# A change to a kernel

A Trainium2 kernel in raw Bass. Each change is traced through the code before it is run; then its result is given, and at the end why.

## The inputs

From the reference program:

~~~python
D_MODEL = 1024
BATCH = 1
SEQ = 256
DEPTH = 2
POOL_GROUPS = 4
POOL_GROUP_DIM = 64
POOL_WINDOWS = (2, 4, 8, 16)
POOL_DIM = POOL_GROUPS * POOL_GROUP_DIM
ATT_HEADS = 8
HEAD_DIM = 64
ATT_DIM = ATT_HEADS * HEAD_DIM
MOBA_BLOCK = 256
MOBA_TOPK = 3
MOBA_Q_CHUNK = 64
ROPE_THETA = 10000.0
SGU_GROUPS = 4
SGU_GROUP_DIM = 64
SGU_DIM = SGU_GROUPS * SGU_GROUP_DIM
SGU_CHUNK = 128
CONV_DIM = 256
CONV_WIDTH = 31
N_BRANCH = 4
FF_DIM = -(-8 * D_MODEL // (3 * 256)) * 256
IN_DIM = POOL_DIM + 3 * ATT_DIM + 2 * SGU_DIM + 2 * CONV_DIM
EPS = 1e-6
NEG = -1e30
kernel_name = 'hybrid_pool_moba_sgu_conv_gated_block'
_drawn_inputs = setup_inputs
def setup_inputs(seed: int = 0) -> dict:
    key = jax.random.key(seed)
    ks = jax.random.split(key, 32)
    L, D = DEPTH, D_MODEL
    def nrm(k, shape, scale):
        return jax.random.normal(k, shape, jnp.float32) * scale
    x = nrm(ks[0], (BATCH, SEQ, D), 1.0)
    positions = (jax.random.randint(ks[1], (BATCH, 1), 0, 1024) + jnp.arange(SEQ)[None, :]).astype(jnp.int32)
    return {
        'x': x,
        'positions': positions,
        'norm_mix_g': 1.0 + nrm(ks[2], (L, D), 0.05),
        'w_in': nrm(ks[3], (L, D, IN_DIM), D ** -0.5),
        'w_gate': nrm(ks[4], (L, D, N_BRANCH * D), D ** -0.5),
        'b_gate': nrm(ks[5], (L, N_BRANCH * D), 0.1),
        'pool_w': nrm(ks[6], (L, POOL_GROUPS, POOL_GROUP_DIM, POOL_GROUP_DIM), POOL_GROUP_DIM ** -0.5),
        'pool_scale': 1.0 + nrm(ks[7], (L, POOL_DIM), 0.1),
        'sgu_norm_g': 1.0 + nrm(ks[8], (L, SGU_DIM), 0.05),
        'sgu_norm_b': nrm(ks[9], (L, SGU_DIM), 0.02),
        'sgu_w': nrm(ks[10], (L, SGU_GROUPS, SGU_CHUNK, SGU_CHUNK), SGU_CHUNK ** -0.5),
        'sgu_b': 1.0 + nrm(ks[11], (L, SGU_GROUPS, SGU_CHUNK), 0.1),
        'conv_w': nrm(ks[12], (L, CONV_WIDTH, CONV_DIM), CONV_WIDTH ** -0.5),
        'conv_b': nrm(ks[13], (L, CONV_DIM), 0.02),
        'conv_norm_g': 1.0 + nrm(ks[14], (L, CONV_DIM), 0.05),
        'conv_norm_b': nrm(ks[15], (L, CONV_DIM), 0.02),
        'w_proj_a': nrm(ks[16], (L, POOL_DIM, D), POOL_DIM ** -0.5),
        'w_proj_b': nrm(ks[17], (L, ATT_DIM, D), ATT_DIM ** -0.5),
        'w_proj_c': nrm(ks[18], (L, SGU_DIM, D), SGU_DIM ** -0.5),
        'w_proj_d': nrm(ks[19], (L, CONV_DIM, D), CONV_DIM ** -0.5),
        'w_o': nrm(ks[20], (L, D, D), D ** -0.5),
        'norm_ffn_g': 1.0 + nrm(ks[21], (L, D), 0.05),
        'w_ffn_in': nrm(ks[22], (L, D, 2 * FF_DIM), D ** -0.5),
        'w_ffn_out': nrm(ks[23], (L, FF_DIM, D), FF_DIM ** -0.5),
        'final_norm_g': 1.0 + nrm(ks[24], (D,), 0.05),
    }
def setup_inputs(seed=0):
    import zlib
    import numpy as np
    out = dict(_drawn_inputs(seed))
    spreads = {}
    factors = {'sgu_norm_g': 3.877,
     'sgu_norm_b': 8.0,
     'conv_b': 3.351,
     'conv_norm_b': 6.914,
     'conv_norm_g': 3.013}
    for name, (base, spread) in spreads.items():
        noise = np.random.default_rng([zlib.crc32(name.encode()), seed]).standard_normal(out[name].shape)
        drawn = base * np.exp(spread * noise) if base else spread * noise
        out[name] = __import__('jax').numpy.asarray(drawn.astype(out[name].dtype))
    for name, factor in factors.items():
        out[name] = (out[name] * factor).astype(out[name].dtype)
    return out
~~~

## The kernel

This version passes the check below. Parts that the changes do not touch are left out, as marked.

~~~python
from contextlib import ExitStack
import numpy as np
import concourse.bass as bass
from concourse import mybir
ALU = mybir.AluOpType
ACT = mybir.ActivationFunctionType
AX = mybir.AxisListType
F32 = mybir.dt.float32
F32R = mybir.dt.float32r
BF16 = mybir.dt.bfloat16
I32 = mybir.dt.int32
P = 128
# ... lines 13 to 15 left out
HEAD_DIM = 64
ROPE_THETA = 10000.0
PAD = 16
RING = 3
UC = 256
W_IN_UNITS = (("q", 256), ("q", 512), ("k", 768), ("k", 1024), ("sgu_v", 2048), ("glu_gate", 2560),
# ... lines 22 to 65 left out
def build(nc, T, out, inv_freq, inv_count):
    L, D, IN_DIM = T["w_in"].shape
    S = T["x"].shape[1]
    FF = T["w_ffn_out"].shape[1]
    KT = D // P
# ... lines 71 to 75 left out
    with ExitStack() as ctx:
        def sb(name, shape, dt=F32):
            return ctx.enter_context(nc.sbuf_tensor(name, shape, dt))
        def sem(name):
            return ctx.enter_context(nc.semaphore(name))
        raw = [sb(f"raw{s}", [P, 8 * UC]) for s in range(RING)]
        w_hi = [sb(f"w_hi{s}", [P, 8 * UC], F32R) for s in range(RING)]
        w_lo = [sb(f"w_lo{s}", [P, 8 * UC], F32R) for s in range(RING)]
        x_res = sb("x_res", [P, KT, S])
        sq = sb("sq", [P, KT, S])
        act2 = sb("act2", [P, KT, 2, S], F32R)
        act_hi, act_lo = act2[:, :, 0, :], act2[:, :, 1, :]
# ... lines 88 to 121 left out
        gain_rows = sb("gain_rows", [2 * L * KT, P])
        gains = sb("gains", [P, 2 * L * KT])
# ... lines 124 to 131 left out
        ident = sb("ident", [P, P])
        ones = sb("ones", [P, P])
        zeros = sb("zeros", [P, P], BF16)
# ... lines 135 to 138 left out
        ifreq = sb("ifreq", [P, 1])
# ... lines 140 to 150 left out
        banks = ctx.enter_context(nc.psum_tensor("bank", [P, 8, 512], F32))
        bank = [banks[:, b, :] for b in range(8)]
        raw_full = [sem(f"raw_full{s}") for s in range(RING)]
        raw_claimed = sem("raw_claimed")
        swap_claimed = sem("swap_claimed")
        hi_ready = [sem(f"hi_ready{s}") for s in range(RING)]
        lo_ready = [sem(f"lo_ready{s}") for s in range(RING)]
# ... lines 158 to 163 stand in the diff
        diag_ready = sem("diag_ready")
        rms_done = sem("rms_done")
        angles_ready = sem("angles_ready")
# ... lines 167 to 173 left out
        ydp_done = sem("ydp_done")
# ... lines 175 to 181 left out
        act_hi_ready = sem("act_hi_ready")
        act_lo_ready = sem("act_lo_ready")
# ... lines 184 to 217 left out
        gain_in = sem("gain_in")
        gains_ready = sem("gains_ready")
        pos_in = sem("pos_in")
# ... lines 221 to 233 stand in the diff
            return t[:, :].rearrange("p (k n) -> p k n", n=D)
        def low(b):
            return bank[b][:, :].rearrange("p (f s) -> p f s", f=2)
# ... lines 237 to 243 left out
        pos_i = gates[:, 8, :].bitcast(I32)
# ... lines 245 to 247 left out
        def _(sp):
            def load(l, slot, use, src, n=UC):
                sp.wait_ge(lo_ready[slot], l * USES + use + 1)
                sp.sem_inc(raw_claimed, 1)
                sp.dma_start(raw[slot][:, :].rearrange("p (k n) -> p k n", n=n), src)\
                    .then_inc(raw_full[slot], 16)
            def swap(l, i):
                sp.wait_ge(bank_free[i], free_at(l, i, f"unit{i}", True))
                sp.sem_inc(swap_claimed, 1)
                src = qk[:, 2 * i:2 * i + 2, :]
                for half in range(2):
                    for head in range(2):
                        a, b = 64 * head + 32 * half, 64 * head + 32 * (1 - half)
                        sp.dma_start(swapped[a:a + 32, 2 * i:2 * i + 2, :], src[b:b + 32, :, :])\
                            .then_inc(swap_in[i], 16)
            def cols(w, l, c0):
                return w[l].rearrange("(k p) n -> p k n", p=P)[:, :, c0:c0 + UC]
            def down(l, r0):
                return T["w_ffn_out"][l].rearrange("(j k p) n -> j p k n", p=P, k=2)[r0]
            def ffn_load(l, kind, j, slot, use):
                if kind == "G":
                    load(l, slot, use, T["w_ffn_in"][l].rearrange("(k p) (h j n) -> h j p k n", p=P, h=2, n=UC)[0, j])
                elif kind == "U":
# ... lines 271 to 279 stand in the diff
                        src = T["w_in"][l].rearrange("(h k p) n -> h p k n", p=P, h=2)
                        load(l, slot, use, src[u - 7, :, :, 1280:1792], n=512)
                    elif u < U_GATE:
                        load(l, slot, use, cols(T["w_in"], l, W_IN_UNITS[u][1]))
                    elif gate_of(u):
                        branch, dp = gate_of(u)
                        load(l, slot, use, cols(T["w_gate"], l, branch * D + dp * UC))
                    elif u in (U_PROJ_A, U_PROJ_C, U_PROJ_D):
                        w = T["w_proj_" + {U_PROJ_A: "a", U_PROJ_C: "c", U_PROJ_D: "d"}[u]]
                        load(l, slot, use, w[l].rearrange("(k p) n -> p k n", p=P), n=D)
                    elif u < U_WO:
                        load(l, slot, use, T["w_proj_b"][l].rearrange("(j k p) n -> j p k n", p=P, k=2)[u - U_PROJ_B],
                             n=D)
                    else:
                        load(l, slot, use, cols(T["w_o"], l, (u - U_WO) * UC))
                ffn_load(l, "G", 0, U_FFN % RING, U_FFN // RING)
                ffn_load(l, "U", 0, (U_FFN + 1) % RING, (U_FFN + 1) // RING)
                with sp.Fori(0, FF_ITERS) as it:
                    for c in range(6):
                        ffn_load(l, "GUO"[c % 3], it * 2 + c // 3 + (c % 3 != 2),
                                 (U_LOOP + c) % RING, it * 2 + (U_LOOP + c) // RING)
                for u in range(U_TAIL, UNITS):
                    c = u - U_TAIL
# ... lines 303 to 309 stand in the diff
                    cs = slice(512 * half, 512 * half + 512)
                    sp.wait_ge(ready, count)
                    sp.dma_start(out[0].rearrange("(t p) d -> t p d", p=P)[t, :, cs], o_nat[:, t, cs])\
                        .then_inc(out_done, 16)
            sp.wait_ge(out_done, 16 * 2 * TT)
        @block.gpsimd
        def _(pool):
            nc.gpsimd.memset(ident[:, :], 0.0).then_inc(pre_const, 1)
            pool.wait_ge(pre_const, 1)
            nc.gpsimd.affine_select(out=ident[:, :], in_=ident[:, :], compare_op=ALU.not_equal, fill=1.0,
                                    base=0, pattern=[[-1, P]], channel_multiplier=1).then_inc(pre_const, 1)
            nc.gpsimd.memset(ones[:, :], 1.0).then_inc(pre_const, 1)
            nc.gpsimd.memset(causal[:, :], 0.0)
            nc.gpsimd.memset(zeros[:, :], 0.0)
            nc.gpsimd.memset(conv_h[:, :, :], 0.0)
            nc.gpsimd.memset(pool_w[:, :, :], 0.0)
            nc.gpsimd.memset(xa[:, :, 0:PAD], 0.0).then_inc(pre_const, 1)
            pool.wait_ge(pre_const, 4)
            nc.gpsimd.tensor_copy(ident16[:, :], ident[:, :])
            nc.gpsimd.affine_select(out=causal[:, :], in_=causal[:, :], compare_op=ALU.is_ge, fill=NEG,
                                    base=0, pattern=[[-1, P]], channel_multiplier=1).then_inc(pre_const, 1)
# ... lines 331 to 338 left out
            magic = 1.5 * 2.0 ** 23
            c1 = 6.28125
# ... lines 341 to 346 stand in the diff
            chain(G.tensor_scalar(turns[:, 1, :], ang[:, 0, :], 1.0 / (2 * np.pi), 0.25, ALU.mult, ALU.add))
            chain(G.tensor_scalar(turns, turns, magic, None, ALU.add))
            chain(G.tensor_scalar(turns, turns, magic, None, ALU.subtract))
            before = ang.to_broadcast([P, 2, S])
            for c in (c1, c2, c3):
                chain(G.tensor_scalar(prod, turns, -c, None, ALU.mult))
# ... lines 353 to 378 left out
            for l in range(L):
# ... lines 380 to 387 left out
                pool.dma_start(ws_nat[:, :, :], T["sgu_w"][l].rearrange("g t s -> t g s")).then_inc(mats_in, 16)
                pool.dma_start(ln_g[:, :], T["sgu_norm_g"][l].partition_broadcast(P)).then_inc(mats_in, 16)
                pool.dma_start(ln_b[:, :], T["sgu_norm_b"][l].partition_broadcast(P)).then_inc(mats_in, 16)
                for g in range(4):
# ... lines 392 to 394 left out
                    pool.dma_start(pool_w[half, g // 2, half], T["pool_w"][l, g]).then_inc(mats_in, 16)
# ... lines 396 to 407 left out
                for g, total in enumerate((s2[:, 0], s4[:, 0], s8, s16)):
                    half = slice(64 * (g % 2), 64 * (g % 2) + 64)
                    link(l, nc.gpsimd.tensor_tensor(pooled[half, g // 2, :], total[half, PAD:E],
                                                    icnt[half, g // 2, :], ALU.mult))
                nc.gpsimd.tensor_tensor(pooled[:, :, :], pooled[:, :, :], xa[:, :, PAD:E], ALU.subtract)\
# ... lines 413 to 416 left out
                nc.gpsimd.tensor_tensor(conv_a[:, 1, :], conv_a[:, 1, :], par[:, cb:cb + 1].to_broadcast([P, S]),
# ... lines 418 to 422 left out
                    m = gates[:, 2 * dp:2 * dp + 2, :].rearrange("p f s -> p (f s)")
                    nc.gpsimd.tensor_tensor(m, m, mtmp[:, i % 2, :], ALU.add).then_inc(madd_done, 1)
# ... lines 425 to 444 stand in the diff
            def split(l, slot, use):
                act.wait_ge(raw_full[slot], (l * USES + use + 1) * 16)
# ... lines 447 to 460 stand in the diff
                b, what = (6, "R1") if n == 0 else (7, "R2")
                act.wait_ge(rms_done, l * 2 + (n + 1))
                copy(rms_b[:, 0, :], bank[b][:, 0:S]).then_inc(bank_free[b], 1)
            def unit_done(l, u):
                act.wait_ge(w_used[u % RING], l * USES + (u // RING + 2))
            def evac(l, u):
                b = u % 4
                if u < 4:
                    unit_done(l, u)
                    copy(qk[:, 2 * u:2 * u + 2, :], low(b)).then_inc(bank_free[b], 1)
                elif u == 4:
                    unit_done(l, u)
                    act.wait_ge(diag_ready, l * 2 + 1)
                    for t in range(TT):
                        last = nc.scalar.activation(zv[:, t, :], low(b)[:, t, :], ACT.Gelu_apprx_tanh,
                                                    scale=rms_t[:, t:t + 1])
# ... lines 477 to 482 left out
                elif u == 5:
                    act.wait_ge(bank_free[b], free_at(l, b, "unit5", True))
                    nc.scalar.activation(glu_t[:, :, :], glu_t[:, :, :], ACT.Tanh, scale=0.5).then_inc(glu_ready, 1)
# ... lines 486 to 488 left out
                elif gate_of(u):
                    branch, dp = gate_of(u)
                    act.wait_ge(bank_free[b], free_at(l, b, f"unit{u}", True))
                    for f in range(2):
                        k = branch * KT + 2 * dp + f
                        last = nc.scalar.activation(gates[:, k, :], gates[:, k, :], ACT.Tanh, scale=0.5,
                                                    bias=half_bg[:, k:k + 1])
                    last.then_inc(gate_ready, 1)
                    if branch == 3:
                        for i in (2, 3) if dp == 3 else (dp - 1,) if dp else ():
                            act.wait_ge(merged_ready, l * 4 + i + 1)
                            copy(y_hi[:, 2 * i:2 * i + 2, :], gates[:, 2 * i:2 * i + 2, :]).then_inc(act_hi_ready, 1)
# ... lines 501 to 507 stand in the diff
                if u == 4:
                    act.wait_ge(par_done, l + 1)
                    copy(par[:, :], bank[6][:, 0:N_ROWS])
                    r0, k = ROWS["b_gate"]
                    nc.scalar.activation(half_bg[:, :], bank[6][:, r0:r0 + k], ACT.Copy, scale=0.5)\
# ... lines 513 to 516 left out
                if u == 7:
                    act.wait_ge(wst_done, l + 1)
                    copy(wsT[:, :, :], bank[6][:, :].rearrange("p (g s) -> p g s", g=4)).then_inc(bank_free[6], 1)
# ... lines 520 to 528 left out
                if u - 1 in ATT:
                    hp = ATT.index(u - 1)
                    act.wait_ge(rden_ready, l * HP + hp + 1)
                    for i in range(2):
                        for q, (a, b) in enumerate(((0, P), (P, 3 * P))):
                            c = 2 * q + i
                            last = nc.scalar.activation(probs[:, i, a:b], probs[:, i, a:b], ACT.Copy,
                                                        scale=rden[:, c:c + 1])
                    last.then_inc(probs_ready, 1)
                if u - 2 in ATT:
                    hp = ATT.index(u - 2)
                    for i in range(2):
                        act.wait_ge(pt_done, l * 2 * HP + 2 * hp + i + 1)
                        copy(probsT[:, i, :], bank[6 + i][:, 0:3 * P]).then_inc(bank_free[6 + i], 1)
                if u - 3 in ATT:
                    hp = ATT.index(u - 3)
                    act.wait_ge(pv_done, l * HP + hp + 1)
                    copy(y_hi[:, 2 + hp, :], bank[6][:, 0:S]).then_inc(yhi_ready, 1)
                if u == 14:
                    act.wait_ge(yc_ready, l + 1)
                    copy(y_hi[:, 6:8, :], yc_f).then_inc(yhi_ready, 1)
                if u == 16:
                    act.wait_ge(pool_done, l + 1)
                    for f in range(2):
                        c = ROWS["pool_scale"][0] + f
                        last = nc.scalar.activation(ya_f[:, f, :], bank[7][:, f * S:(f + 1) * S], ACT.Copy,
                                                    scale=par[:, c:c + 1])
# ... lines 556 to 562 stand in the diff
                        last = nc.scalar.activation(yd_f[:, f, :], bank[5][:, f * S:(f + 1) * S], ACT.Identity,
                                                    scale=par[:, cg:cg + 1], bias=par[:, cb:cb + 1])
# ... lines 565 to 571 stand in the diff
                    square(l, 1, u - U_WO)
            def ffn_corr(l, slot, use, j, up, first=False):
                if not first:
# ... lines 575 to 577 left out
                copy(o[:, 0, :], c[:, 0, :])
                act.wait_ge(w_used[slot], l * USES + (use + 2))
                copy(o[:, 1, :], c[:, 1, :]).then_inc(corr_copied, 1)
            def ffn_silu(l, j):
                act.wait_ge(ffg_ready, l * FF_STEPS + (j + 1))
                nc.scalar.activation(ff_g, ff_g, ACT.Silu).then_inc(silu_done, 1)
# ... lines 584 to 600 stand in the diff
                        split(l, (u + 3) % RING, (u + 3) // RING)
                    evac(l, u)
                    misc(l, u)
                    if urgent:
                        split(l, (u + 3) % RING, (u + 3) // RING)
                ffn_corr(l, U_FFN % RING, U_FFN // RING, 0, False, True)
                split(l, (U_FFN + 3) % RING, (U_FFN + 3) // RING)
# ... lines 608 to 611 left out
                def ffn_unit(l, base_u, use0, it, c):
                    ahead = c + 2
                    split(l, (base_u + ahead) % RING, use0 + ((base_u + ahead) // RING - base_u // RING))
# ... lines 615 to 626 left out
            for n, h in enumerate((0, 2, 1, 3)):
                act.wait_ge(pre_pe, 2 + n)
# ... lines 629 to 631 left out
            for h in (0, 2):
                o = o_nat[:, h // 2, 0:512]
                nc.scalar.activation(o, o, ACT.Copy, scale=st[:, 2 + h // 2:3 + h // 2]).then_inc(pre_act, 1)
        @block.tensor
        def _(pe):
# ... lines 637 to 640 left out
            def weights(l, slot, use):
                pe.wait_ge(lo_ready[slot], l * USES + use + 2)
            def bank_wait(l, b, what):
                pe.wait_ge(bank_free[b], free_at(l, b, what))
            def unit(l, slot, b, a_hi=act_hi, a_lo=act_lo):
# ... lines 646 to 651 left out
                last.then_inc(w_used[slot], 1)
            def unit_pair(slot, b, i, a_hi=act_hi, a_lo=act_lo):
                hi, lo = kview(w_hi[slot]), kview(w_lo[slot])
                for f in range(2):
                    fs = slice(f * P, f * P + P)
                    for k in (2 * i, 2 * i + 1):
                        last = mm3(low(b)[:, f, :], hi[:, k, fs], lo[:, k, fs], a_hi[:, k, :], a_lo[:, k, :],
                                   k == 0 and f == 0, k == KT - 1, skip=True)
                return last
            def unit_early(slot, b, ready):
                for i in range(KT // 2):
                    pe.wait_ge(act_lo_ready, ready + (i + 1))
                    last = unit_pair(slot, b, i)
                last.then_inc(w_used[slot], 1)
            def unit_natural(slot, b):
# ... lines 667 to 674 left out
                last.then_inc(w_used[slot], 1)
            def unit_v(slot, half):
# ... lines 677 to 684 left out
                last.then_inc(w_used[slot], 1)
# ... lines 686 to 693 left out
            def unit_rows(slot, b0, hi_in, lo_in, first, last_k, done=None, order=range(4), free=None):
# ... lines 695 to 705 left out
                last.then_inc(w_used[slot], 1)
# ... lines 707 to 721 left out
            def misc(l, u):
# ... lines 723 to 792 left out
                if u == 21:
                    bank_wait(l, 5, "cT1")
                    pe.wait_ge(conv_tap, l * CW + CW)
                    pe.wait_ge(conv_tap2, l * (CW + 1) + (CW + 1))
                    for t in range(TT):
                        for f in range(2):
# ... lines 799 to 805 stand in the diff
                        for f in range(2):
                            last = nc.tensor.transpose(bank[5][:, f * S + t * P:f * S + (t + 1) * P],
                                                       conv_n[:, t, f * P:(f + 1) * P], ident[:, :])
                    last.then_inc(ct2_done, 1)
            def ffn_in(l, slot, use, b, j):
                weights(l, slot, use)
                pe.wait_ge(bank_free[b], l * len(BANKS[b]) + (j + (FFN_FROM[b] + 1)))
                ffn_half(slot, b, 0, range(KT)).then_inc(half_done, 1)
                ffn_half(slot, b, 1, range(KT)).then_inc(w_used[slot], 1)
            def ffn_out(l, slot, use, even, j, last_unit=False):
                weights(l, slot, use)
                pe.wait_ge(fflo_ready, l * FF_STEPS + (j + 1))
                e = 0 if even else 1
                unit_rows(slot, 4, [ff_hi[:, e, k, :] for k in range(2)], [ff_lo[:, e, k, :] for k in range(2)],
                          False, last_unit, done=ydp_done if last_unit else None)
            def proj(l, u):
                which, k0, b0, ready = {U_PROJ_A: ("A", 0, 0, 1), U_PROJ_C: ("C", 6, 4, 1), U_PROJ_B: ("B", 2, 0, 2),
                                        U_PROJ_B + 1: ("B", 4, 0, 2), U_PROJ_D: ("D", 8, 4, 3)}[u]
                pe.wait_ge(ylo_ready, l * 3 + ready)
                first, complete = u != U_PROJ_B + 1, u != U_PROJ_B
# ... lines 826 to 847 stand in the diff
                            bank_wait(l, V_BANK[t], f"unit{7 + t}")
                    elif u != 8 and (u < U_PROJ_A or u >= U_GATE_D):
                        bank_wait(l, u % 4, f"unit{u}")
                    if u == 0:
                        unit_early(u % RING, u % 4, l * 12)
                    elif u < N_IN and W_IN_UNITS[u][0] in ("v0", "v1"):
                        unit_v(u % RING, u - 7)
                    elif u < N_IN and W_IN_UNITS[u][0] == "sgu_v":
# ... lines 856 to 860 left out
                    misc(l, u)
                for i in range(2):
# ... lines 863 to 865 left out
                    for k in range(2):
                        if i == 0:
                            pe.wait_ge(act_lo_ready, l * 12 + (4 + k + 1))
                        unit_pair(u % RING, i, k, y_hi, y_lo)
                for k in (2, 3):
                    pe.wait_ge(act_lo_ready, l * 12 + (4 + k + 1))
                    for i in range(2):
                        slot = (U_WO + i) % RING
                        last = unit_pair(slot, i, k, y_hi, y_lo)
                        if k == 3:
                            last.then_inc(w_used[slot], 1)
                for i in (2, 3):
                    u = U_WO + i
                    weights(l, u % RING, u // RING)
# ... lines 880 to 886 stand in the diff
                    if i == 3:
                        norm_stat(l, 1)
                    for f in range(2):
                        last = ffn_half(slot, 0, f, (2 * i, 2 * i + 1))
                        if f == 0 and i == 3:
# ... lines 892 to 898 stand in the diff
                ffn_half(slot, 2, 1, range(KT)).then_inc(w_used[slot], 1)
                for b in range(4, 8):
                    pe.wait_ge(bank_free[b], free_at(l, b, {4: "stat2", 7: "R2"}.get(b, "D"), True))
                    nc.tensor.matmul(bank[b][:, 0:1], zeros[:, 0:P], zeros[:, 0:1], start=True, stop=False,
# ... lines 903 to 911 left out
                ffn_pair(l, U_TAIL, U_TAIL // RING, FF_ITERS)
                u = UNITS - 1
# ... lines 914 to 920 stand in the diff
                                               ident[:, :])
                last.then_inc(pre_pe, 1)
        @block.vector
        def _(dve):
            dve.sem_inc(lo_ready[0], 1)
# ... lines 926 to 938 left out
            def rsqrt(l, o, v, tmp, bits):
                link(l, V.tensor_scalar(bits, v.bitcast(I32), 1, None, ALU.logical_shift_right))
                link(l, V.tensor_scalar(v, v, -0.5, None, ALU.mult))
                link(l, V.tensor_scalar(o.bitcast(I32), bits, -1.0, float(0x5F3759DF), ALU.mult, ALU.add))
                for _ in range(3):
                    link(l, V.tensor_tensor(tmp, o, o, ALU.mult))
                    link(l, V.tensor_tensor(tmp, tmp, v, ALU.mult))
                    link(l, V.scalar_tensor_tensor(o, tmp, 1.5, o, ALU.add, ALU.mult))
            def split(l, slot, use):
                dve.wait_ge(hi_ready[slot], l * USES + use + 1)
                V.tensor_tensor(w_lo[slot][:, :], raw[slot][:, :], w_hi[slot][:, :].bitcast(F32), ALU.subtract)\
                    .then_inc(lo_ready[slot], 1)
            def x_update(l, n, i):
                xv = x_res[:, 2 * i:2 * i + 2, :]
                if n == 0:
                    V.tensor_tensor(xv, low(4 + i), xv, ALU.add).then_inc(x_ready, 1)
                else:
# ... lines 956 to 962 stand in the diff
                dve.wait_ge(act_hi_ready, l * 12 + (8 * n + i + 1))
                for f in range(2):
                    k = 2 * i + f
                    last = V.scalar_tensor_tensor(act_lo[:, k, :], x_res[:, k, :],
                                                  gains[:, l * KT + n * L * KT + k:l * KT + n * L * KT + k + 1],
                                                  act_hi[:, k, :].bitcast(F32), ALU.mult, ALU.subtract)
                last.then_inc(act_lo_ready, 1)
            def square_sum(l, n, i):
                dve.wait_ge(sq_done, l * 8 + (4 * n + i + 1))
                link(l, V.tensor_tensor(sq[:, 0:2, :], sq[:, 0:2, :], sq[:, 2 * i:2 * i + 2, :], ALU.add))
                if i == 3:
                    V.tensor_tensor(sq[:, 0, :], sq[:, 0, :], sq[:, 1, :], ALU.add).then_inc(ssum_ready, 1)
            def norm_scale(l, n):
                b, what = (7, "stat1") if n == 0 else (4, "stat2")
                dve.wait_ge(stat_done, l * 2 + (n + 1))
                V.tensor_scalar(st[:, 0:2], bank[b][:, 0:2], 1.0 / D, EPS, ALU.mult, ALU.add).then_inc(bank_free[b], 1)
# ... lines 979 to 985 left out
            def unit_done(l, u):
                dve.wait_ge(w_used[u % RING], l * USES + (u // RING + 2))
            def lo_of(o_lo, src, o_hi, count, l):
                dve.wait_ge(yhi_ready, l * 7 + count)
                return V.tensor_tensor(o_lo, src, o_hi.bitcast(F32), ALU.subtract)
            def conv_taps(l, w0, w1):
                for w in range(w0, w1):
                    c = ROWS["conv_w"][0] + 2 * w
                    src = conv_h[:, 0, 32 - (CW - 1) + w:32 - (CW - 1) + w + S]
                    if w == 0:
                        cb = ROWS["conv_b"][0]
                        ins = V.tensor_scalar(conv_a[:, 0, :], src, par[:, c:c + 1], par[:, cb:cb + 1],
                                              ALU.mult, ALU.add)
                    else:
                        dve.wait_ge(conv_tap, l * CW + w)
                        ins = V.scalar_tensor_tensor(conv_a[:, 0, :], src, par[:, c:c + 1], conv_a[:, 0, :],
# ... lines 1002 to 1009 stand in the diff
                        link(l, V.tensor_tensor(cos_r[:, :, :], cos_r[:, :, :], rms_b[:, :, :], ALU.mult))
                        link(l, V.tensor_tensor(sin_r[:, :, :], sin_r[:, :, :], rms_b[:, :, :], ALU.mult))
                    r, dst = swapped[:, 2 * i:2 * i + 2, :], qk[:, 2 * i:2 * i + 2, :]
                    dve.wait_ge(swap_in[i], l * 64 + 64)
                    V.tensor_tensor(r, r, sin_r[:, :, :].to_broadcast([P, 2, S]), ALU.mult)
                    link(l, V.tensor_tensor(dst, dst, cos_r[:, :, :].to_broadcast([P, 2, S]), ALU.mult))
# ... lines 1016 to 1019 left out
                if u == 6:
                    dve.wait_ge(glu_ready, l + 1)
                    link(l, V.tensor_scalar(glu_t[:, :, :], glu_t[:, :, :], 0.5, 0.5, ALU.mult, ALU.add))
                    link(l, V.tensor_tensor(glu_t[:, :, :], glu_t[:, :, :], rms_b[:, :, :].to_broadcast([P, 2, S]),
# ... lines 1024 to 1039 left out
                if u == 8:
# ... lines 1041 to 1053 left out
                    V.tensor_tensor(zv[:, :, :], zv[:, :, :],
                                    ln_b[:, :].unsqueeze(1).to_broadcast([P, TT, 256]), ALU.add).then_inc(vn_ready, 1)
                if u in ATT:
# ... lines 1057 to 1062 left out
                    V.tensor_scalar(nmx[:, :], mx[:, :], -SCALE, None, ALU.mult).then_inc(nmx_ready, 1)
# ... lines 1064 to 1068 left out
                if u == 13:
# ... lines 1070 to 1077 left out
                    V.tensor_tensor(yc_f, yc_f, zu[:, :, :], ALU.mult).then_inc(yc_ready, 1)
# ... lines 1079 to 1092 left out
                if u == 21:
# ... lines 1094 to 1099 left out
                    link(l, V.tensor_scalar(st[:, 8:10], mv[:, :, 1], EPS, None, ALU.add))
                    rsqrt(l, st[:, 10:12], st[:, 8:10], st[:, 12:14], ist[:, 2:4])
                    for t in range(TT):
# ... lines 1103 to 1113 stand in the diff
                    conv_taps(l, w0, w0 + TAPS[u])
            def gated(which, dp, b, o):
                k = {"A": 0, "B": 1, "C": 2, "D": 3}[which] * KT + 2 * dp
                return V.scalar_tensor_tensor(o, gates[:, k:k + 2, :], 1.0, low(b), ALU.add, ALU.mult)
            def merge(l, u):
                if u in (U_PROJ_A, U_PROJ_C, U_PROJ_B + 1):
# ... lines 1120 to 1122 left out
                    for i, dp in enumerate(ORDER_A if which == "A" else range(4)):
# ... lines 1124 to 1166 left out
            def merged_lo(l, i):
                dve.wait_ge(act_hi_ready, l * 12 + (4 + i + 1))
                V.tensor_tensor(y_lo[:, 2 * i:2 * i + 2, :], gates[:, 2 * i:2 * i + 2, :],
                                y_hi[:, 2 * i:2 * i + 2, :].bitcast(F32), ALU.subtract).then_inc(act_lo_ready, 1)
            def ffn_gate(l, slot, use, j):
                dve.wait_ge(w_used[slot], l * USES + (use + 2))
# ... lines 1173 to 1175 left out
                V.tensor_tensor(ff_g, ff_g, rms_b[:, :, :].to_broadcast([P, 2, S]), ALU.mult).then_inc(ffg_ready, 1)
            def ffn_up(l, slot, use, j, first=False):
                dve.wait_ge(silu_done, l * FF_STEPS + (j + 1))
                V.tensor_tensor(ff_g, ff_g, rms_b[:, :, :].to_broadcast([P, 2, S]), ALU.mult).then_inc(ffs_ready, 1)
                dve.wait_ge(w_used[slot], l * USES + (use + 2))
# ... lines 1181 to 1186 left out
                V.tensor_tensor(ff_a, ff_g, ff_u, ALU.mult).then_inc(ffa_ready, 1)
            def ffn_lo(l, even, j):
                e = 0 if even else 1
# ... lines 1190 to 1213 stand in the diff
                    misc(l, u)
                    merge(l, u)
                    if u == U_FFN - 1:
                        norm_scale(l, 1)
                    if not U_GATE_D <= u < U_WO - 1:
                        split(l, (u + 3) % RING, (u + 3) // RING)
                split(l, (U_FFN + 3) % RING, (U_FFN + 3) // RING)
# ... lines 1221 to 1224 left out
                def ffn_unit(l, base_u, use0, it, c):
                    ahead = c + 2
                    split(l, (base_u + ahead) % RING, use0 + ((base_u + ahead) // RING - base_u // RING))
# ... lines 1228 to 1242 left out
            for i in range(4):
                y_wait(L, i)
# ... lines 1245 to 1254 left out
            for h in (1, 3):
                V.scalar_tensor_tensor(o_nat[:, h // 2, 512:1024], bank[h][:, :], st[:, 2 + h // 2:3 + h // 2],
                                       g_fin[:, 512:1024], ALU.mult, ALU.mult).then_inc(pre_dve, 1)
# ... lines 1258 to 1260 left out
def kernel(**inputs):
# ... lines 1262 to 1266 left out
    arrays, T = {}, {}
    for name in _INS:
        a = _np.ascontiguousarray(inputs[name])
        arrays[f"in_{name}"] = a
        T[name] = nc.dram_tensor(f"in_{name}", a.shape, _mybir.dt.from_np(a.dtype), kind="ExternalInput").ap()
    S = inputs["x"].shape[1]
    half = HEAD_DIM // 2
    freq = (1.0 / (_np.float32(ROPE_THETA) ** (_np.arange(half, dtype=_np.float32) / half))).astype(_np.float32)
    consts = {
        "inv_freq": _np.tile(_np.concatenate([-freq, freq]), P // HEAD_DIM).reshape(P, 1),
# ... lines 1277 to 1287 left out
~~~

## The check

Each version is built for the chip and then run in the instruction-level simulator with its race detector on. The run must end, and the outputs must be finite and agree with the reference within bounds. A version can fail by a data race, a semaphore race, a deadlock, NaN or inf, wrong values, a read of memory that it has not written, or a refusal by the build. The simulator fills memory that was never written with NaN and refuses most reads of bytes that still belong to an earlier tile.

## Change 1, to the kernel above

~~~diff
--- before.py
+++ after.py
@@ -158,6 +158,10 @@
         w_used = [sem(f"w_used{s}") for s in range(RING)]
         bank_free = [sem(f"bank_free{b}") for b in range(8)]
         x_ready = sem("x_ready")
+        quarter_in = [[sem(f"quarter_in{u}{i}") for i in range(3)] for u in range(2)]
+        quarter_hi = [sem(f"quarter_hi{u}") for u in range(2)]
+        quarter_lo = [sem(f"quarter_lo{u}") for u in range(2)]
+        xt_done = sem("xt_done")
         sq_done = sem("sq_done")
         ssum_ready = sem("ssum_ready")
         stat_done = sem("stat_done")
@@ -221,13 +225,14 @@
         icnt_in = sem("icnt_in")
         gfin_in = sem("gfin_in")
         pre_const = sem("pre_const")
-        pre_x0 = sem("pre_x0")
         pre_dve = sem("pre_dve")
         pre_act = sem("pre_act")
         pre_pe = sem("pre_pe")
         out_done = sem("out_done")
         def free_at(l, b, what, after=False):
             return l * len(BANKS[b]) + (BANKS[b].index(what) + (2 if after else 1))
+        def x_at(l, n, i):
+            return l * 8 + 4 * n + i - 3
         def kview(t):
             return t[:, :].rearrange("p (k n) -> p k n", n=UC)
         def wide(t):
@@ -271,9 +276,19 @@
                     load(l, slot, use, T["w_ffn_in"][l].rearrange("(k p) (h j n) -> h j p k n", p=P, h=2, n=UC)[1, j])
                 else:
                     load(l, slot, use, down(l, j), n=D)
+            for i, name in enumerate(("norm_mix_g", "norm_ffn_g")):
+                sp.dma_start(gain_rows[i * L * KT:(i + 1) * L * KT, :], T[name].rearrange("l (r p) -> (l r) p", p=P))\
+                    .then_inc(gain_in, 16)
+            for u in range(2):
+                for i in range(4):
+                    sp.dma_start(kview(raw[u])[:, 2 * i:2 * i + 2, :],
+                                 cols(T["w_in"], 0, W_IN_UNITS[u][1])[:, 2 * i:2 * i + 2, :])\
+                        .then_inc(quarter_in[u][i] if i < 3 else raw_full[u], 16)
             for l in range(L):
                 for u in range(U_FFN):
                     slot, use = u % RING, u // RING
+                    if l == 0 and u < 2:
+                        continue
                     if 6 <= u <= 9:
                         swap(l, u - 6)
                     if u < U_GATE and W_IN_UNITS[u][0] in ("v0", "v1"):
@@ -303,7 +318,7 @@
                     kind = "GUO"[c % 3] if u < UNITS - 1 else "O"
                     j = J_TAIL + c // 3 - (kind == "O") if u < UNITS - 1 else FF_STEPS - 1
                     ffn_load(l, kind, j, u % RING, u // RING)
-            sp.wait_ge(x_ready, 8 * L)
+            sp.wait_ge(x_ready, x_at(L, 0, -1))
             sp.dma_start(g_fin, T["final_norm_g"].partition_broadcast(P)).then_inc(gfin_in, 16)
             for t in range(TT):
                 for half, (ready, count) in enumerate(((pre_act, 5 + t), (pre_dve, PRE_DVE_OUT + t + 1))):
@@ -341,6 +356,7 @@
             c2 = float(np.float32(np.round((2 * np.pi - c1) * 2 ** 20) / 2 ** 20))
             c3 = float(np.float32(2 * np.pi - c1 - c2))
             pool.wait_ge(pos_in, 16 * 2)
+            pool.wait_ge(act_lo_ready, 4)
             chain(G.tensor_copy(posf[:, 0, :], pos_i))
             chain(G.tensor_tensor(ang[:, 0, :], posf[:, 0, :], ifreq[:, 0:1].to_broadcast([P, S]), ALU.mult))
             G.tensor_scalar(turns[:, 0, :], ang[:, 0, :], 1.0 / (2 * np.pi), None, ALU.mult)
@@ -425,20 +441,17 @@
             assert n[0] == L * POOL_CHAIN_PER_LAYER
         @block.scalar
         def _(act):
-            act.dma_start(pos_i, T["positions"].to_broadcast([P, S])).then_inc(pos_in, 16)
-            act.dma_start(ifreq[:, :], inv_freq).then_inc(pos_in, 16)
-            for i, name in enumerate(("norm_mix_g", "norm_ffn_g")):
-                act.dma_start(gain_rows[i * L * KT:(i + 1) * L * KT, :], T[name].rearrange("l (r p) -> (l r) p", p=P))\
-                    .then_inc(gain_in, 16)
             for i in range(4):
                 cs = slice(i * 2 * P, (i + 1) * 2 * P)
                 act.dma_start(x_nat[:, :, cs], T["x"][0].rearrange("(t p) d -> p t d", p=P)[:, :, cs])\
                     .then_inc(x_in[i], 16)
+            act.dma_start(pos_i, T["positions"].to_broadcast([P, S])).then_inc(pos_in, 16)
+            act.dma_start(ifreq[:, :], inv_freq).then_inc(pos_in, 16)
             for s in (1, 2):
                 act.sem_inc(lo_ready[s], 1)
             for s in range(RING):
                 act.sem_inc(w_used[s], 1)
-            for b in range(8):
+            for b in range(4):
                 act.sem_inc(bank_free[b], 1)
             def copy(o, i):
                 return nc.scalar.activation(o, i, ACT.Copy)
@@ -447,14 +460,14 @@
                 act.wait_ge(w_used[slot], l * USES + use + 1)
                 copy(w_hi[slot][:, :], raw[slot][:, :]).then_inc(hi_ready[slot], 1)
             def xg_hi(l, n, i):
-                act.wait_ge(x_ready, l * 8 + (4 * n + i + 1))
+                act.wait_ge(x_ready, x_at(l, n, i))
                 for f in range(2):
                     k = 2 * i + f
                     last = nc.scalar.activation(act_hi[:, k, :], x_res[:, k, :], ACT.Copy,
                                                 scale=gains[:, l * KT + n * L * KT + k:l * KT + n * L * KT + k + 1])
                 last.then_inc(act_hi_ready, 1)
             def square(l, n, i):
-                act.wait_ge(x_ready, l * 8 + (4 * n + i + 1))
+                act.wait_ge(x_ready, x_at(l, n, i))
                 nc.scalar.activation(sq[:, 2 * i:2 * i + 2, :], x_res[:, 2 * i:2 * i + 2, :], ACT.Square)\
                     .then_inc(sq_done, 1)
             def rms_copy(l, n):
@@ -501,7 +514,7 @@
                 elif U_WO <= u < U_FFN:
                     xg_hi(l, 1, u - U_WO)
             def misc(l, u):
-                if u == 1:
+                if u == (3 if l == 0 else 1):
                     act.wait_ge(angles_ready, 1)
                     nc.scalar.activation(sin_r[:, 0, :], angles[:, 0, :], ACT.Sin)
                     nc.scalar.activation(cos_r[:, 0, :], angles[:, 1, :], ACT.Sin).then_inc(table_ready, 1)
@@ -556,7 +569,7 @@
                     last.then_inc(bank_free[7], 1)
                     act.wait_ge(bank_free[7], free_at(l, 7, "pool", True))
                     copy(y_hi[:, 0:2, :], ya_f).then_inc(yhi_ready, 1)
-                if u == 23:
+                if u == 22:
                     act.wait_ge(ct2_done, l + 1)
                     for f in range(2):
                         cg, cb = ROWS["conv_norm_g"][0] + f, ROWS["conv_norm_b"][0] + f
@@ -565,7 +578,7 @@
                     last.then_inc(bank_free[5], 1)
                     act.wait_ge(bank_free[5], free_at(l, 5, "cT2", True))
                     nc.scalar.activation(swish_t[:, :, :], yd_f[:, :, :], ACT.Tanh, scale=0.5).then_inc(swish_ready, 1)
-                if u == 25:
+                if u == 24:
                     act.wait_ge(yd_ready, l + 1)
                     copy(y_hi[:, 8:10, :], yd_f[:, :, :]).then_inc(yhi_ready, 1)
                 if U_WO <= u < U_FFN:
@@ -584,17 +597,41 @@
             def ffn_hi(l, even, j):
                 act.wait_ge(ffa_ready, l * FF_STEPS + (j + 1))
                 copy(ff_hi[:, 0 if even else 1, :, :], ff_a).then_inc(ffhi_ready, 1)
+            def quarter(u, i):
+                act.wait_ge(quarter_in[u][i] if i < 3 else raw_full[u], 16)
+                act.wait_ge(w_used[u], 1)
+                copy(kview(w_hi[u])[:, 2 * i:2 * i + 2, :], kview(raw[u])[:, 2 * i:2 * i + 2, :])\
+                    .then_inc(quarter_hi[u] if i < 3 else hi_ready[u], 1)
+            def first_x(i):
+                act.wait_ge(xt_done, i + 1)
+                for f in range(2):
+                    k = 2 * i + f
+                    last = nc.scalar.activation(act_hi[:, k, :], low(4 + i)[:, f, :], ACT.Copy, scale=gains[:, k:k + 1])
+                last.then_inc(act_hi_ready, 1)
+            act.wait_ge(gains_ready, 1)
+            for i in range(4):
+                quarter(0, i)
+                first_x(i)
+            for i in range(4):
+                quarter(1, i)
+            for i in range(4):
+                act.wait_ge(act_lo_ready, i + 1)
+                nc.scalar.activation(sq[:, 2 * i:2 * i + 2, :], low(4 + i), ACT.Square).then_inc(sq_done, 1)
+            split(0, 2, 0)
+            for i in (3, 2, 1, 0):
+                copy(x_res[:, 2 * i:2 * i + 2, :], low(4 + i)).then_inc(bank_free[4 + i], 1)
             for l in range(L):
-                split(l, 0, 0)
-                xg_hi(l, 0, 0)
-                square(l, 0, 0)
-                xg_hi(l, 0, 1)
-                split(l, 1, 0)
-                xg_hi(l, 0, 2)
-                xg_hi(l, 0, 3)
-                for i in range(1, 4):
-                    square(l, 0, i)
-                split(l, 2, 0)
+                if l > 0:
+                    split(l, 0, 0)
+                    xg_hi(l, 0, 0)
+                    square(l, 0, 0)
+                    xg_hi(l, 0, 1)
+                    split(l, 1, 0)
+                    xg_hi(l, 0, 2)
+                    xg_hi(l, 0, 3)
+                    for i in range(1, 4):
+                        square(l, 0, i)
+                    split(l, 2, 0)
                 for u in range(U_FFN):
                     urgent = u in (U_WO - 1, U_FFN - 1)
                     if not urgent:
@@ -799,7 +836,7 @@
                             last = nc.tensor.transpose(bank[5][:, t * 256 + f * P:t * 256 + (f + 1) * P],
                                                        conv_a[:, f, t * P:(t + 1) * P], ident[:, :])
                     last.then_inc(ct1_done, 1)
-                if u == 23:
+                if u == 22:
                     bank_wait(l, 5, "cT2")
                     pe.wait_ge(bank_free[5], free_at(l, 5, "cT1", True))
                     for t in range(TT):
@@ -826,22 +863,49 @@
                 unit_rows(u % RING, b0, [y_hi[:, k0 + k, :] for k in range(2)], [y_lo[:, k0 + k, :] for k in range(2)],
                           first, complete, done=pj_done if complete and which != "D" else None,
                           order=ORDER_A if which == "A" else range(4), free=(l, which) if first else None)
-            pe.wait_ge(pre_const, 3)
-            pe.wait_ge(gain_in, 16 * 2)
-            nc.tensor.transpose(bank[0][:, 0:2 * L * KT], gain_rows[:, :], ident[0:2 * L * KT, 0:2 * L * KT])\
-                .then_inc(pre_pe, 1)
-            for i in range(4):
+            def warm(n):
+                for _ in range(n):
+                    nc.tensor.matmul(bank[3][:, 0:P], zeros[:, :], zeros[:, :], start=True, stop=True)
+            def first_x(i):
                 pe.wait_ge(x_in[i], 16)
                 for f in range(2):
                     for t in range(TT):
                         k = 2 * i + f
                         last = nc.tensor.transpose(low(4 + i)[:, f, t * P:(t + 1) * P], x_nat[:, t, k * P:(k + 1) * P],
                                                    ident[:, :])
-                last.then_inc(ydp_done, 1)
+                last.then_inc(xt_done, 1)
+            def quarter(u, i):
+                if i < 3:
+                    pe.wait_ge(quarter_lo[u], i + 1)
+                else:
+                    weights(0, u, 0)
+                return unit_pair(u, u, i)
+            pe.wait_ge(pre_const, 4)
+            warm(16)
+            pe.wait_ge(gain_in, 16 * 2)
+            nc.tensor.transpose(bank[0][:, 0:2 * L * KT], gain_rows[:, :], ident[0:2 * L * KT, 0:2 * L * KT])\
+                .then_inc(pre_pe, 1)
+            warm(8)
+            first_x(0)
+            first_x(1)
             pe.wait_ge(gains_ready, 1)
+            warm(8)
+            for i in range(4):
+                pe.wait_ge(act_lo_ready, i + 1)
+                last = quarter(0, i)
+                if i < 2:
+                    first_x(2 + i)
+            last.then_inc(w_used[0], 1)
             pe.wait_ge(pre_const, 5)
             for l in range(L):
                 for u in range(U_WO):
+                    if l == 0 and u < 2:
+                        if u == 1:
+                            for i in range(4):
+                                last = quarter(1, i)
+                            last.then_inc(w_used[1], 1)
+                            misc(l, u)
+                        continue
                     weights(l, u % RING, u // RING)
                     if u == 7:
                         for t in range(TT):
@@ -880,7 +944,7 @@
                     pe.wait_ge(bank_free[i], free_at(l, i, f"unit{U_GATE_D + i}", True))
                     unit(l, u % RING, i, y_hi, y_lo)
                 slot = U_FFN % RING
-                pe.wait_ge(x_ready, l * 8 + 6)
+                pe.wait_ge(x_ready, x_at(l, 1, 1))
                 weights(l, slot, U_FFN // RING)
                 for i in range(KT // 2):
                     pe.wait_ge(act_lo_ready, l * 12 + (8 + i + 1))
@@ -892,7 +956,7 @@
                             last.then_inc(half_done, 1)
                 last.then_inc(w_used[slot], 1)
                 slot = (U_FFN + 1) % RING
-                pe.wait_ge(x_ready, l * 8 + 8)
+                pe.wait_ge(x_ready, x_at(l, 1, 3))
                 weights(l, slot, (U_FFN + 1) // RING)
                 ffn_half(slot, 2, 0, range(KT)).then_inc(half_done, 1)
                 norm_rms(l, 1)
@@ -914,7 +978,7 @@
                 ffn_out(l, u % RING, u // RING, True, FF_STEPS - 1, last_unit=True)
             for n, h in enumerate((0, 2, 1, 3)):
                 if n % 2 == 0:
-                    pe.wait_ge(x_ready, 8 * L + (2 if n == 0 else 4))
+                    pe.wait_ge(x_ready, x_at(L, 0, 1 if n == 0 else 3))
                 for c in range(4):
                     k = 4 * (h % 2) + c
                     last = nc.tensor.transpose(bank[h][:, c * P:(c + 1) * P], x_res[:, k, (h // 2) * P:(h // 2 + 1) * P],
@@ -956,7 +1020,7 @@
                     V.scalar_tensor_tensor(xv, low(i), 0.5, xv, ALU.mult, ALU.add).then_inc(x_ready, 1)
             def y_wait(l, i):
                 if i < 3:
-                    dve.wait_ge(ydp_done, l * 3 + (i + 2))
+                    dve.wait_ge(ydp_done, (l - 1) * 3 + (i + 1))
                 else:
                     dve.wait_ge(w_used[(UNITS - 1) % RING], l * USES + 1)
             def xg_lo(l, n, i):
@@ -1002,8 +1066,9 @@
                                                      ALU.mult, ALU.add)
                     ins.then_inc(conv_tap, 1)
             def misc(l, u):
-                if 3 <= u <= 6:
-                    i = u - 3
+                rope = 4 if l == 0 else 3
+                if rope <= u < rope + 4:
+                    i = u - rope
                     if i == 0:
                         dve.wait_ge(bank_free[6], free_at(l, 6, "R1", True))
                         dve.wait_ge(table_ready, l + 1)
@@ -1103,11 +1168,11 @@
                         last = V.tensor_scalar(conv_n[:, t, :], nat[:, t, :], mv[:, t, 0:1], st[:, 10 + t:11 + t],
                                                ALU.subtract, ALU.mult)
                     last.then_inc(bank_free[5], 1)
-                if u == 24:
+                if u == 23:
                     dve.wait_ge(swish_ready, l + 1)
                     link(l, V.tensor_scalar(swish_t[:, :, :], swish_t[:, :, :], 0.5, 0.5, ALU.mult, ALU.add))
                     V.tensor_tensor(yd_f[:, :, :], yd_f[:, :, :], swish_t[:, :, :], ALU.mult).then_inc(yd_ready, 1)
-                if u == 26:
+                if u == 25:
                     lo_of(y_lo[:, 8:10, :], yd_f[:, :, :], y_hi[:, 8:10, :], 7, l).then_inc(ylo_ready, 1)
                 if u in TAPS:
                     w0 = sum(TAPS[v] for v in TAPS if v < u)
@@ -1190,24 +1255,46 @@
                 dve.wait_ge(ffhi_ready, l * FF_STEPS + (j + 1))
                 V.tensor_tensor(ff_lo[:, e, :, :], ff_a, ff_hi[:, e, :, :].bitcast(F32), ALU.subtract)\
                     .then_inc(fflo_ready, 1)
-            V.memset(x_res[:, :, :], 0.0).then_inc(pre_x0, 1)
-            dve.wait_ge(pre_x0, 1)
             dve.wait_ge(pre_pe, 1)
             V.tensor_copy(gains[:, :], bank[0][:, 0:2 * L * KT]).then_inc(gains_ready, 1)
             dve.wait_ge(gains_ready, 1)
+            def quarter(u, i):
+                if i < 3:
+                    dve.wait_ge(quarter_hi[u], i + 1)
+                else:
+                    dve.wait_ge(hi_ready[u], 1)
+                ks = slice(2 * i, 2 * i + 2)
+                V.tensor_tensor(kview(w_lo[u])[:, ks, :], kview(raw[u])[:, ks, :], kview(w_hi[u])[:, ks, :].bitcast(F32),
+                                ALU.subtract).then_inc(quarter_lo[u] if i < 3 else lo_ready[u], 1)
+            def first_x(i):
+                dve.wait_ge(act_hi_ready, i + 1)
+                for f in range(2):
+                    k = 2 * i + f
+                    last = V.scalar_tensor_tensor(act_lo[:, k, :], low(4 + i)[:, f, :], gains[:, k:k + 1],
+                                                  act_hi[:, k, :].bitcast(F32), ALU.mult, ALU.subtract)
+                last.then_inc(act_lo_ready, 1)
+            for i in range(4):
+                quarter(0, i)
+                first_x(i)
+            for i in range(4):
+                quarter(1, i)
             dve.wait_ge(pre_const, 5)
+            for i in range(1, 4):
+                square_sum(0, 0, i)
+            split(0, 2, 0)
             for l in range(L):
-                split(l, 0, 0)
-                for i in range(4):
-                    y_wait(l, i)
-                    x_update(l, 0, i)
-                    if i >= 1:
-                        xg_lo(l, 0, i - 1)
-                xg_lo(l, 0, 3)
-                split(l, 1, 0)
-                for i in range(1, 4):
-                    square_sum(l, 0, i)
-                split(l, 2, 0)
+                if l > 0:
+                    split(l, 0, 0)
+                    for i in range(4):
+                        y_wait(l, i)
+                        x_update(l, 0, i)
+                        if i >= 1:
+                            xg_lo(l, 0, i - 1)
+                    xg_lo(l, 0, 3)
+                    split(l, 1, 0)
+                    for i in range(1, 4):
+                        square_sum(l, 0, i)
+                    split(l, 2, 0)
                 for u in range(U_FFN):
                     if u == 1:
                         norm_scale(l, 0)
~~~

### Trace

1. Hunks in order.
- New semaphores `quarter_in`, `quarter_hi`, `quarter_lo`, `xt_done`; `pre_x0` goes.
- `x_at(l, n, i)` replaces `l * 8 + (4 * n + i + 1)`.
- SP issues the gain rows and units 0 and 1 in quarters into `raw[0]` and `raw[1]`; the layer 0 loop skips `u < 2`.
- SP waits `x_at(L, 0, -1)` before `g_fin`.
- Pool waits `act_lo_ready >= 4` before the angles.
- ACT issues x first, then positions; `bank_free` starts at 1 for banks 0 to 3 only.
- `xg_hi` and `square` use `x_at`; the Sin tables move to u = 3 in layer 0; the conv chain moves up one unit on ACT, PE and DVE.
- ACT, PE and DVE get a layer 0 prologue (`quarter`, `first_x`, `warm`); banks 0, 1, 3, 4 to 7.
- `y_wait` loses the four preload counts; rope moves to u = 4..7 in layer 0; the memset of `x_res` goes.

2. Counts of `x_ready`. Layer 0 no longer runs `x_update(0, 0, i)`, so four increments vanish. `x_at(0,1,0)` = 4-3 = 1 and `x_at(0,1,3)` = 4, the first four increments. `x_at(1,0,0)` = 5. PE's `x_at(l,1,1)` = 8l+2 replaces 8l+6. The tail gives `x_at(L,0,-1)` = 8L-4, `x_at(L,0,1)` = 8L-2, `x_at(L,0,3)` = 8L. Every constant falls by exactly 4.

3. `ydp_done`. It formerly had four preload increments, then three per layer. The old need at l = 1, i = 0 was 5; the new `(l - 1) * 3 + (i + 1)` gives 1, and l = 2, i = 2 gives 6. Each is the old value less 4. PE now increments `xt_done` for the transposes, so the two streams do not mix.

4. Quarter loads. For u = 0, i = 0..2 the DMAs raise `quarter_in[0][i]` by 16 each, and i = 3 raises `raw_full[0]` by 16. Could one DMA's early increments satisfy another's wait? Each in-flight quarter has its own semaphore, so 16 means that quarter has landed. `split` for use 1 later needs `raw_full[0]` = 32, which is 16 plus one `load`. That load waits `lo_ready[0] >= 2`: 1 from `dve.sem_inc` and 1 from DVE's quarter 3, which runs after DVE quarters 0 to 2 and after ACT's reads through `quarter_hi` and `hi_ready`. The raw slot is free by then.

5. Is the missing `raw_claimed` increment a hang? `load` raises it once per unit and two loads are skipped, so its total drops by 2. No printed line waits on it; lines left out might. It stays an open risk only because lines left out might wait on it.

6. Prologue progress by hand. Pool reaches `pre_const` = 4 alone. PE warms bank 3, waits `gain_in` 32 (SP's two DMAs), transposes into bank 0 and raises `pre_pe`. DVE copies the gains and raises `gains_ready`. PE runs `first_x(0)` and `first_x(1)`: `xt_done` = 2. ACT runs `quarter(0,0)`, then `first_x(0)` on `xt_done >= 1`: `act_hi_ready` = 1. DVE runs `quarter(0,0)` on `quarter_hi >= 1`, then `first_x(0)`: `act_lo_ready` = 1. PE runs `quarter(0,0)` on `quarter_lo >= 1`, then `first_x(2)`: `xt_done` = 3.
ACT's `first_x(2)` needs that 3, which needs only the first DVE pair. `first_x(3)` needs 4, after PE's `quarter(0,1)` with `act_lo_ready` 2. The last trip, i = 3, needs `lo_ready[0] >= 2` from DVE's `hi_ready` branch. No engine waits on something behind itself.

7. Unit 1 and unit 2. ACT's `quarter(1, i)` feeds DVE's `quarter(1, i)`, and PE runs it inside the loop at u = 1 into bank 1. ACT squares wait on `act_lo_ready`, already coming; DVE's `square_sum(0,0,1)` waits `sq_done >= 2`, the last 4. ACT's `split(0,2,0)` does not wait on DVE's sums. The `w_used` counts become 2 for slots 0 and 1, so `unit_done(0, 0)` closes.

8. PE calls `misc(l, 1)` but not `misc(0, 0)`. Whether `misc` has a u = 0 arm stands in lines left out. DVE's `norm_scale` runs at u == 1, consistent with a stat at u = 1, but the printed lines do not prove it.

9. Bank conflicts in banks 4 to 7. PE writes `low(4 + i)` before `xt_done = i + 1`. ACT reads it in `first_x`, DVE reads it after `act_hi_ready >= i + 1`, and ACT squares it only after `act_lo_ready >= i + 1`. The ACT and DVE reads of one bank thus never overlap, which matters because the Trainium skill's PSUM page counts even two reads by ScalarE and VectorE in one bank and quadrant as a collision. The final ACT copy raises `bank_free[4 + i]` to 1.

10. Could the stat matmul hit bank 7 while ACT still copies it? `ssum_ready` depends on the squares only, so `bank_free[7]` has to guard it. The start value now comes from the copy, and `free_at` asks at least 1. The body of `norm_stat` is left out; copying i = 3 first and raising bank 7 first fit such a wait.

11. `x_res` without the memset. Four copies cover all eight k. The first DVE reader is `x_update(0, 1, i)`. Before it, DVE waits `bank_free[6]` past "R1", raised by ACT's `rms_copy`, which follows the four copies in ACT's strict FIFO. Ordered.

12. `warm`. It reads bf16 `zeros`, set by Pool before the `xa` memset that raises `pre_const` to 4, each core working its own partitions in order. The writes go to bank 3 on PE only; nobody reads them, and unit 3 later starts its own group. Bank 0's gains are read before `gains_ready`, which PE waits for before `quarter(0, 0)`. Its start flag falls at k == 0 and f == 0 only, and the interleaved transposes use banks 6 and 7, outside that zero region.

13. Rope shift. ACT fills the tables at u = 3 on `angles_ready`; Pool needs `act_lo_ready >= 4`, which step 6 supplies without ACT's loop. DVE at u = 7 needs `swap_in[3]`, issued by SP before load 9, after load 8's `lo_ready[2] >= 3`: the initial 1, unit 2 and unit 5 (split by DVE at u = 2). No cycle. The angle scratch lies in left-out lines except `pos_i` in `gates[:, 8, :]`, whose gate values come at later units, after the `table_ready` wait.

14. Conv chain. PE's cT2 at 22 waits bank 5 freed by DVE at 21. ACT at 22 waits `ct2_done`, DVE at 23 `swish_ready`, ACT at 24 `yd_ready`, DVE at 25 `yhi_ready` 7. Each consumer follows its producer by unit or within one, and the `BANKS[5]` order cT1, cT2 is kept. The attention copies must come before u = 24; `ATT` is left out.

15. Operands: the DVE `first_x` takes one PSUM tensor, one SBUF tensor and a pointer scalar, which is legal. The riskiest new access is the stat write to bank 7 after the late ACT copy, closed by `.then_inc(bank_free[4 + i], 1)` with the start value limited to `range(4)`. No fault shows in the printed lines; the forecast is a pass, with residual risk in the unseen `misc` arms and `raw_claimed`.

Verdict before the run: it passes the check (chance of passing: 75 in 100).

### Result

The version passed the check.

## Why change 1 passed

A near version failed with a data race:

~~~text
PsumBankConflict: PSUM bank conflict (core 0): Activation READ(bank) and the earlier DVE READ(bank) both use PSUM bank 6, partitions 0-31, and nothing orders them: the earlier instruction is DVE instruction #10 and engine Activation is only synchronized with DVE instructions through #7.
[cut]
~~~

From that version to this one:

~~~diff
--- before.py
+++ after.py
@@ -616,8 +616,8 @@
                 quarter(1, i)
             for i in range(4):
+                act.wait_ge(act_lo_ready, i + 1)
                 nc.scalar.activation(sq[:, 2 * i:2 * i + 2, :], low(4 + i), ACT.Square).then_inc(sq_done, 1)
             split(0, 2, 0)
             for i in (3, 2, 1, 0):
-                act.wait_ge(act_lo_ready, i + 1)
                 copy(x_res[:, 2 * i:2 * i + 2, :], low(4 + i)).then_inc(bank_free[4 + i], 1)
             for l in range(L):
~~~

Banks 4 to 7 are now read by two engines in the prologue. DVE's `first_x` reads `low(4 + i)[:, f, :]` for `act_lo`, while ACT's squares and copies to `x_res` read the same banks. The line that orders them is `act.wait_ge(act_lo_ready, i + 1)` in front of the `ACT.Square`. DVE raises `act_lo_ready` on its last read of bank 4 + i.

The near version placed that wait in the copy loop, after the squares. Counting from the gains copy as DVE #1, `quarter` is one instruction and `first_x` two, so #6 and #7 are `first_x(1)` and #9 and #10 are `first_x(2)`.

ACT had already waited for `xt_done` 4, and PE writes bank 7 only after `act_lo_ready` 2. That gives ACT order through DVE #7, as the message says, so the squares of banks 4 and 5 were covered by that chain. The read at bank 6, i = 2, was not; the pair is the square against #10, since ACT's `first_x(2)` comes before #10 through `act_hi_ready` and the copies stood behind the moved wait.

With the wait at the squares, the later copies need none. The deciding rule is in the message and on the PSUM skill page: two different engines reading one bank and quadrant at once collide.

On a chip. No chip run of this version is shown, and a pass in the simulator leaves that open.

The trace in hindsight. The forecast was right. Step 9 decided it: ACT "squares it only after `act_lo_ready >= i + 1`", the very wait the near version moved. Step 15 ranked the stat write to bank 7 riskiest; the near run shows a break at the ACT squares instead. Steps 5, 8, 10 and 14 rested on left-out lines: `raw_claimed`, PE's `misc` at u = 0, `norm_stat` and `ATT`. The pass settles these for the simulator.

When a prologue lets two engines read the same PSUM bank directly, check that the second engine's next read after the first engine's reads, not a later one, has in front of it a wait or a chain that covers the first engine's last read of that bank, because two reads also collide.
